# A change to a kernel

A Trainium2 kernel in raw Bass. Each change is traced through the code before it is run; then its result is given, and at the end why.

## The inputs

From the reference program:

~~~python
D_MODEL = 1024
BATCH = 1
SEQ = 256
DEPTH = 1
DEC_BATCH = 8
DEC_SEQ = 4
PAST_LEN = 1024
PAGE_SIZE = 128
MLA_HEADS = 8
MLA_NOPE = 64
MLA_ROPE = 32
MLA_V = 64
Q_LORA = 384
KV_LORA = 256
MLA_SCALE = (MLA_NOPE + MLA_ROPE) ** -0.5
DSA_HEADS = 8
DSA_KV_HEADS = 2
DSA_HEAD_DIM = 64
DSA_SCALE = DSA_HEAD_DIM ** -0.5
IDX_HEADS = 8
IDX_DIM = 64
IDX_ROPE = 32
IDX_TOPK_MAX = 256
IDX_W_SCALE = (IDX_HEADS * IDX_DIM) ** -0.5
REL_BUCKETS = 32
REL_MAX_DIST = 128
PEER_HEADS = 8
PEER_NKEYS = 128
PEER_EXPERTS = PEER_NKEYS * PEER_NKEYS
PEER_QDIM = 256
PEER_HALF = PEER_QDIM // 2
PEER_TOPK = 16
PEER_CHUNK = 256
ROPE_THETA = 10000.0
NORM_EPS = 1e-6
Q_BLOCK = 128
SPLITS = (Q_LORA, KV_LORA, MLA_ROPE, DSA_HEADS * DSA_HEAD_DIM, DSA_KV_HEADS * DSA_HEAD_DIM,
          DSA_KV_HEADS * DSA_HEAD_DIM, IDX_HEADS * IDX_DIM, IDX_DIM, IDX_HEADS)
D_IN = sum(SPLITS)
MIX_WIDTH = MLA_HEADS * MLA_V + DSA_HEADS * DSA_HEAD_DIM
kernel_name = 'hybrid_mla_dsa_peer_step'
~~~

The reference program's inputs, by name, type and shape:

~~~text
x_prompt: float32 [1, 256, 1024]
x_sample: float32 [8, 4, 1024]
cache_ckv: float32 [1, 80, 128, 256]
cache_krope: float32 [1, 80, 128, 32]
cache_k: float32 [1, 80, 128, 2, 64]
cache_v: float32 [1, 80, 128, 2, 64]
cache_kidx: float32 [1, 80, 128, 64]
page_table: int32 [8, 8]
rel_bias: float32 [32, 8]
g_attn: float32 [1, 1024]
w_in: float32 [1, 1024, 2024]
g_q: float32 [1, 384]
w_uq: float32 [1, 384, 768]
g_kv: float32 [1, 256]
w_uk: float32 [1, 256, 8, 64]
w_uv: float32 [1, 256, 8, 64]
w_out: float32 [1, 1024, 1024]
g_ffn: float32 [1, 1024]
w_pq: float32 [1, 1024, 2048]
peer_keys: float32 [1, 8, 2, 128, 128]
peer_u: float32 [1, 16384, 1024]
peer_v: float32 [1, 16384, 1024]
g_final: float32 [1024]
~~~

## The kernel

This version passes the check below. Parts that the changes do not touch are left out, as marked.

~~~python
import math
from contextlib import ExitStack
import numpy as np
import concourse.bass as bass
from concourse import mybir
F32 = mybir.dt.float32
U32 = mybir.dt.uint32
I32 = mybir.dt.int32
ALU = mybir.AluOpType
ACT = mybir.ActivationFunctionType
AX = mybir.AxisListType
DM, SEQ, NB, NT, PAST, PAGE = 1024, 256, 8, 4, 1024, 128
NPG = PAST // PAGE
NH, NOPE, ROPE, VD = 8, 64, 32, 64
QL, KVL = 384, 256
# ... lines 16 to 28 left out
SPL = [QL, KVL, ROPE, NH * HD, KG * HD, KG * HD, NH * IDX, IDX, NH]
# ... lines 30 to 32 left out
ZC = [512, 512, 512, DIN - 1536]
# ... lines 34 to 52 left out
GB, GRP, BLK, SUB = 4, 2, 256, 4
STEPS = GRP * SUB
# ... lines 55 to 59 left out
SHARES = [16 * CHOOSE, FRONT + 12 + 9 * W_PROMPT, FRONT + 3 * W_INDEX + 2 * STEPS * sum(W_MID.values())]
# ... lines 61 to 63 left out
U_PLACE, U_LAST, U_USE = [], [], []
for n in range(sum(SLOTS)):
    places = [*range(RU), *(RU + i for i, (a, b) in enumerate(U_GUESTS) if a <= n <= b)]
    last = {p: max([m for m in range(n) if U_PLACE[m] == p], default=-1) for p in places}
    U_PLACE.append(min(places, key=lambda p: (last[p], p)))
    U_LAST.append(last[U_PLACE[n]])
# ... lines 70 to 73 left out
def build(nc, inp, cst, out, scr_b, scr_d, scr_s, scr_z1, scr_z2):
    ctx = ExitStack()
    with ctx:
# ... lines 77 to 91 left out
        g_kv = sb("g_kv_sb", [128, KVL])
# ... lines 93 to 97 left out
        uk_t = sb("uk_t", [128, HR, KVL])
# ... lines 99 to 107 left out
        ckv_nat = sb("ckv_nat", [128, 3, KVL])
        v_nat = sb("v_nat", [128, 3, 128])
# ... lines 110 to 122 left out
        wflat = sb("wring", [128, NW * 8 * CW])
# ... lines 124 to 167 left out
        nat_c = [f.rearrange("p (b k c) -> p b k c", b=GB, k=2) for f in pages_f]
        kd_t = [p[:, :, :, 0:128] for p in nat_c]
        nat_v = [p[:, :, :, 128:256] for p in nat_c]
# ... lines 171 to 175 left out
        ckp_t = keys_s.rearrange("p (b c k) -> p b c k", b=GB, c=2)
# ... lines 177 to 179 left out
        part = [region(f"part{i}", 128, KVL) for i in range(SUB)]
        whole = region("whole", 128, KVL)
# ... lines 182 to 195 left out
        si = region("si", 128, 16, PTOP)
        si_u = region("si_u", 128, 16, PTOP).bitcast(U32)
        cv = region("cv", 128, NH, PTOP)
        ci = region("ci", 128, NH, PTOP).bitcast(U32)
        ca = region("ca", 128, NH, PTOP).bitcast(U32)
        ea = region("ea", 128, NH * PTOP)
        eb = region("eb", 128, NH * PTOP)
        eu = region("eu", 128, NH * PTOP).bitcast(U32)
        gt = region("gt", 128, NH, PTOP)
        q_pre = [shared[:, 2304 + 128 * i:2432 + 128 * i] for i in range(2)]
        cand = ql_f[:, 0:512].rearrange("p (h c) -> p h c", h=2)
        hot = ql_f[:, 512:1024].rearrange("p (s c) -> p s c", c=16)
        lodge = [rows_f[:, 0:4096], rows_f[:, 4096:8192], rows_f[:, 8192:12288], wflat[:, :]]
        LODGED = [[("in", 0), ("out", 0), ("pq", 1)], [("in", 1), ("out", 1), ("pq", 2)], [("in", 2), ("pq", 3)], [("in", 3)]]
        first_pq = [f[:, :].rearrange("p (k c) -> p k c", k=8) for f in (zflat, ql_f)]
        xr_f = xr[:, :, :].rearrange("p a b -> p (a b)")
        bias_df = bias_d[:, :, :].rearrange("p h k -> p (h k)")
        zs = [z, z, bias_df[0:32, 0:DIN]]
        z1_kept = xr_f[:, 0:1024]
        z2_kept = [f[:, :, :].rearrange("p a b -> p (a b)") for f in spread]
        junk = [z[:, 0:DM], shared[:, 0:DM], shared[0:32, 2 * DM:3 * DM]]
        x_root = [small[0:128, 5 + t:6 + t] for t in range(3)]
        x_in_sb = [x[0], x[1], shared[0:32, DM:2 * DM]]
        xt_in = [xt[0], rows_f[:, 12288:13312].rearrange("p (k n) -> p k n", k=8), xt_2[:, :].rearrange("p (k n) -> p k n", k=8)]
        hot_u = ql_f[0:32, 0:GU]
        relb = small[0:32, 120:128]
        bias_row = bias_df[0:NH, 0:GU]
        acc = ctx.enter_context(nc.psum_tensor("acc", [128, DM], F32))
        banks = [ctx.enter_context(nc.psum_tensor(f"bank{i}", [128, 512], F32)) for i in range(NRING)]
        bank_full = [sem(f"bank{i}_full") for i in range(NRING)]
        bank_free = [sem(f"bank{i}_free") for i in range(NRING)]
        turn = {}
        def take(pe, name):
            n = turn[name] = len(turn)
            if n >= NRING:
                pe.wait_ge(bank_free[n % NRING], n // NRING)
            return banks[n % NRING]
        def full(ins, name):
            ins.then_inc(bank_full[turn[name] % NRING], 1)
        def ready(eng, name):
            n = turn[name]
            eng.wait_ge(bank_full[n % NRING], n // NRING + 1)
            return banks[n % NRING]
        def drained(ins, name):
            ins.then_inc(bank_free[turn[name] % NRING], 1)
        def read_done(eng, name):
            n = turn[name]
            eng.wait_ge(bank_free[n % NRING], n // NRING + 1)
        class Signal:
            def __init__(self, name, steps, unit=1):
                self.sem, self.unit, self.sent = sem(name), unit, 0
                self.at = {k: i + 1 for i, k in enumerate(steps)}
            def send(self, ins, step):
                self.sent += 1
                assert self.at[step] == self.sent, (self.at, step)
                ins.then_inc(self.sem, self.unit)
            def wait(self, eng, step):
                eng.wait_ge(self.sem, self.at[step] * self.unit)
        tiles = [0, 1, 2]
        first_in = sem("first_consts_in")
        w_in_half = sem("first_half_of_w_in_0_in")
        consts_in = sem("consts_in")
        hot_in, post_in, keys_in = sem("hot_in"), sem("post_consts_in"), sem("keys_in")
        lodge_in = [sem(f"lodge{i}_in") for i in range(4)]
        first_pq_in = sem("first_pq_in")
        z1_out, z2_out, z_in = sem("z1_stored"), sem("z2_stored"), sem("z_loaded")
        small_w_in = sem("small_w_in")
        x_in = [sem(f"x{t}_in") for t in tiles]
        y_out = sem("y_stored")
        w_in_slot = [sem(f"w_slot{i}_in") for i in range(4)]
        wslots = [f.rearrange("p (k c) -> p k c", k=8) for f in (wflat[:, 0:2048], wflat[:, 2048:4096], zflat[:, :], ql_f[:, :])]
        PLACES = {(1, "out"): (0, 1, 2, 3), (1, "pq"): (0, 1, 2, 0, 1, 2, 0, 1),
                  (2, "out"): (0, 1, 2, 3), (2, "pq"): (0, 1, 2, 0, 1, 2, 0, 1)}
        CHUNKS = [(t, w, c) for t in (1, 2) for w, n in (("out", 4), ("pq", 8)) for c in range(n)]
        page_ids_in = sem("page_ids_in")
        idx_in = [sem(f"index_pages{b}_in") for b in range(2)]
        lat_in = [sem(f"latent_pages{i}_in") for i in range(3)]
        kv_in = [sem(f"kv_pages{i}_in") for i in range(3)]
        scr_d_out, scr_s_out, bias_in = sem("scratch_d_out"), sem("scratch_s_out"), sem("bias_in")
        bias_row_out = sem("bias_row_stored")
        stored_z = sem("stored_z")
        x_root_ready = Signal("x_root_ready", tiles)
        cq_ready = Signal("cq_ready", tiles)
        post_ready = Signal("post_ready", tiles)
        qrope_ready = Signal("qrope_ready", tiles)
        HG = [NH * P[1] * (t + 1) // 512 for t in (0, 1)]
        probs_ready = Signal("probs_ready", [(k, t, g) for t in (0, 1) for k in "md" for g in range(HG[t])])
        STEPS_S = [(k, e) for k in "md" for e in range(STEPS)]
        GROUPS_S = [(k, g) for k in "md" for g in range(GRP)]
        logits_sb = Signal("logits_sb", list(probs_ready.at) + STEPS_S)
        exps_ready = Signal("exps_ready", list(probs_ready.at) + STEPS_S)
        shift_ready = Signal("block_shifts_ready", GROUPS_S)
        factor_ready = Signal("block_factors_ready", GROUPS_S)
        whole_ready = Signal("whole_ready", GROUPS_S)
        queries_ready = sem("sample_queries_ready")
        relu_used = Signal("relu_used", [(t, g) for t in (0, 1) for g in range(HG[t])])
        wexp_ready = Signal("wexp_ready", [0])
        sel_ready = Signal("sel_ready", tiles)
        w_even_used = Signal("w_even_used", [c for c in CHUNKS if c[2] % 2 == 0])
        xn2_ready = Signal("xn2_ready", tiles)
        ROOTS = [("x", 0), ("x", 1), ("x", 2), ("z", 0), ("h", 0), ("z", 1), ("h", 1), ("z", 2), ("y", 0), ("h", 2), ("y", 1),
                 ("y", 2)]
        square_ready = Signal("mean_square_ready", [r for r in ROOTS if r[0] != "y"])
        root_ready = Signal("root_ready", ROOTS)
        gate_sub = sem("gate_sub")
        gate_exp = sem("gate_exp")
        slots_ready = sem("slots_ready")
        chain_v, chain_a = sem("vector_chain"), sem("scalar_chain")
        links = {"v": 0, "a": 0}
        def link(eng, ins):
            k, s = {id(nc.vector): ("v", chain_v), id(nc.scalar): ("a", chain_a)}[id(eng)]
            links[k] += 1
            ins.then_inc(s, 1)
            eng.wait_ge(s, links[k])
        def place(n):
            t, w, c = CHUNKS[n]
            return PLACES[t, w][c]
        def chunk_count(n):
            return 16 * sum(place(m) == place(n) for m in range(n + 1))
        def lodge_view(f, w, c):
            if w == "in":
                return f[:, 0:8 * ZC[c]].rearrange("p (k c) -> p k c", k=8)
            return f.rearrange("p (h k c) -> p h k c", h=2, k=8)
        def lodged(eng, w, c):
            i = [k for k in range(4) if (w, c) in LODGED[k]][0]
            eng.wait_ge(lodge_in[i], 16 * (LODGED[i].index((w, c)) + 1))
            return lodge_view(lodge[i], w, c)
        u_in = [sem(f"u{i}_in") for i in range(RU + 2)]
        v_in = [sem(f"v{i}_in") for i in range(RV)]
        dots_done = sem("dots_done")
        spread_done, sums_done = sem("spread_weights_of_quads_done"), sem("sums_of_quads_done")
        bias_s_in = sem("sample_bias_in")
        y_ready = Signal("y_ready", tiles)
        handovers = {}
        class Experts:
            def __init__(self, name, slot, lag):
                self.slot, self.lag, self.done, self.n = slot, lag, 0, 0
                self.log = handovers[name] = []
            def front(self, t):
                self.t, self.weight = t, 0
            def share(self, w):
                if self.t:
                    self.advance(w)
            def advance(self, w):
                self.weight += w
# ... lines 341 to 363 left out
        def _(pe):
# ... lines 365 to 422 left out
            def heads_part(t):
# ... lines 424 to 431 left out
                for j in range(2):
                    tr(b[:, j * 128:j * 128 + n], ckv_nat[0:n, t, j * 128:(j + 1) * 128])
# ... lines 434 to 479 left out
            def prompt(t):
# ... lines 481 to 499 left out
                            mm(o, ql_t[:, 0, h, :], ckv_t[:, 0, 0:nk], True, False)
                            mm(o, ql_t[:, 1, h, :], ckv_t[:, 1, 0:nk], False, False)
                            i = mm(o, qq_t[IDX:QKD, h, :], kk_t[IDX:QKD, 0:nk], False, True)
                        else:
                            g2 = h // HR
                            mm(o, qb_t[g2 * 64:g2 * 64 + 64, h % HR, :], kb_t[g2 * 64:g2 * 64 + 64, 0:nk], True, False)
                            i = mm(o, ident[:, :], iscore[:, 0:nk], False, True)
                    full(i, (kind, t, g))
                def probs(n, kind, g):
                    probs_ready.wait(pe, (kind, t, g))
                    b = take(pe, (kind + "pt", t, g))
                    for j in range(4):
                        i = tr(b[:, j * 128:(j + 1) * 128], s_b[n % 2][:, j * 128:(j + 1) * 128])
                    full(i, (kind + "pt", t, g))
                def attend(n, kind, g):
                    read_done(pe, (kind + "pt", t, g))
                    if kind == "m":
                        for c in range(2):
                            b = take(pe, ("ol", t, g, c))
                            for j in range(hp):
                                for k in range(t + 1):
                                    i = mm(b[:, j * 128:(j + 1) * 128], ckv_nat[:, k, c * 128:(c + 1) * 128],
                                           p_t[n % 2][:, (j * (t + 1) + k) * 128:(j * (t + 1) + k + 1) * 128],
                                           k == 0, k == t)
                            full(i, ("ol", t, g, c))
                    else:
                        b = take(pe, ("od", t, g))
                        for j in range(hp):
                            h = g * hp + j
                            for k in range(t + 1):
                                i = mm(b[(h // HR) * 64:(h // HR) * 64 + 64, j * 128:(j + 1) * 128],
                                       v_nat[:, k, (h // HR) * 64:(h // HR) * 64 + 64],
                                       p_t[n % 2][:, (j * (t + 1) + k) * 128:(j * (t + 1) + k + 1) * 128],
                                       k == 0, k == t)
                        full(i, ("od", t, g))
                logits(*steps[0])
                for n in range(2 * HG[t] + 1):
                    if n < HG[t]:
                        for r in range(TOPK_P // 8 // HG[t]):
                            share(1)
                    if n + 1 < 2 * HG[t]:
                        logits(*steps[n + 1])
                    if t == 0 and n < 2:
                        z_product(1, n)
                    if n:
                        probs(n - 1, *steps[n - 1])
                        attend(n - 1, *steps[n - 1])
                    if n == HG[t] + 1:
                        read_done(pe, ("ol", t, HG[t] - 1, 1))
                        values_up(t)
                    share(W_PROMPT)
                read_done(pe, ("uv", t))
                read_done(pe, ("od", t, HG[t] - 1))
            def sample():
                r0 = ROW0[2]
                new = slice(r0, r0 + 32)
                def group(a, g):
                    return a[:, GB * g:GB * g + GB, :].rearrange("p b q -> p (b q)")
                def index_logits(b):
                    pe.wait_ge(idx_in[b], 16 * 4 * NB)
                    for g in range(GRP):
                        k = take(pe, ("is", b, g))
                        for c in range(2):
                            i = mm(k[64 * c:64 * c + 64, :], q_idx_s[:, 2 * g + c, :], ki_t[b][:, 2 * g + c, :])
                        full(i, ("is", b, g))
                def index_sums(b):
                    read_done(pe, ("is", b, 1))
                    k = take(pe, ("ir", b))
                    for g in range(GRP):
# ... lines 569 to 577 stand in the diff
                            for c in range(2):
                                for p in range(2):
                                    i = tr(k[:, (2 * c + p) * 128:(2 * c + p + 1) * 128],
                                           nat_c[e % 3][:, q, p, c * 128:(c + 1) * 128])
                            full(i, ("pc", e, q))
                def logits(kind, e):
                    g, last = e // SUB, e % SUB == SUB - 1
                    c0 = e % SUB * BLK
                    if kind == "m":
                        read_done(pe, ("pc", e, GB - 1))
                    k = take(pe, (kind + "s", e))
                    n, o = k[:, BLK:BLK + 32], k[:, 0:BLK]
                    if kind == "m":
                        if last:
                            mm(n, ident[:, :], newmask[:, g, :], True, False)
                            for c in range(2):
                                mm(n, group(ql_s[:, c, :, :], g), ckv_t[:, c, new], False, False)
                            mm(n, group(qq_s[IDX:QKD, :, :], g), kk_t[IDX:QKD, new], False, True)
                        mm(o, q_rope_s[:, g, :], kr_t[e % 3], True, False)
                        for c in range(2):
# ... lines 598 to 610 stand in the diff
                    k = take(pe, (kind + "spt", e))
                    for p in range(2):
                        i = tr(k[:, p * 128:(p + 1) * 128], s_s[e % 2][:, p * 128:(p + 1) * 128])
                    if e % SUB == SUB - 1:
                        i = tr(k[0:32, BLK:BLK + 128], s_s[e % 2][:, BLK:BLK + 32])
                    full(i, (kind + "spt", e))
                def attend(kind, e):
# ... lines 618 to 628 stand in the diff
                def fold(kind, g):
                    whole_ready.wait(pe, (kind, g))
                    k = take(pe, (kind + "fold", g))
                    for c in range(2 if kind == "m" else 1):
                        i = tr(k[:, c * 128:(c + 1) * 128], whole[:, c * 128:(c + 1) * 128])
                    full(i, (kind + "fold", g))
                wexp_ready.wait(pe, 0)
                k = take(pe, ("wcol",))
                for g in range(GRP):
                    i = mm(k[:, g:g + 1], wexp[:, g, :], ones[:, :])
                full(i, ("wcol",))
                read_done(pe, ("ql", 2, 3))
                pe.wait_ge(queries_ready, 1)
                index_logits(0)
                k = take(pe, ("is", "new"))
                for g in range(GRP):
                    i = mm(k[:, 32 * g:32 * g + 32], group(qq_s[0:IDX, :, :], g), kk_t[0:IDX, new])
                full(i, ("is", "new"))
                share(W_INDEX)
                index_sums(0)
                share(W_INDEX)
                index_logits(1)
                index_sums(1)
                read_done(pe, ("is", "new"))
                k = take(pe, ("ir", "new"))
                for g in range(GRP):
                    i = mm(k[0:32, 0:32], rowsum[:, g, :], s_s[0][:, 32 * g:32 * g + 32], g == 0, g == 1)
                full(i, ("ir", "new"))
                share(W_INDEX)
                for kind in "md":
                    if kind == "d":
                        experts.closer(4)
                        sel_ready.wait(pe, 2)
                    transposed(kind, 0)
                    logits(kind, 0)
                    if kind == "d":
                        fold("m", 1)
                        read_done(pe, ("mfold", 1))
                        values_up(2)
                    for e in range(STEPS):
                        if e < STEPS - 1:
                            transposed(kind, e + 1)
                        share(W_MID[kind])
                        turn(kind, e)
                        if e < STEPS - 1:
                            logits(kind, e + 1)
                        attend(kind, e)
                        if e == SUB + 1:
                            fold(kind, 0)
                        share(W_MID[kind])
                fold("d", 1)
                read_done(pe, ("dfold", 1))
            def blocks_of_sample(b, half, x_k, w_k, k):
                for j in range(2):
                    g = 64 * half + 32 * j
                    i = mm(b[g:g + 32, 0:128], x_k[:, 0:32], w_k[:, j * 128:(j + 1) * 128], k == 0, k == 7)
                return i
            def wo_product(c, t):
                b = take(pe, ("wo", c, t))
                if t == 0:
                    w = lodged(pe, "out", c)
                    for k in range(8):
                        i = mm(b[:, :].rearrange("p (h c) -> p h c", h=2), mix_t[t][:, k, :], w[:, :, k, :], k == 0, k == 7)
                else:
                    for half in range(2):
                        key = (t, "out", 2 * c + half)
                        w = chunk_wait(key)
                        for k in range(8):
                            if t == 1:
# ... lines 698 to 704 left out
            def first_query_product():
                pe.wait_ge(first_pq_in, 32)
                pe.wait_ge(keys_in, 16)
                for h, part in enumerate("ab"):
                    b = take(pe, ("pq", part, 0))
# ... lines 710 to 712 left out
                    full(i, ("pq", part, 0))
                    read_done(pe, ("pq", part, 0))
# ... lines 715 to 718 left out
            def query_product(c, t):
                n = P[t]
                b = take(pe, ("pq", c, t))
                for half in range(2 if t == 2 else 0):
                    w = chunk_wait((t, "pq", 2 * c + half))
                    for k in range(8):
                        i = blocks_of_sample(b, half, xt[t][:, k, :], w[:, k, :], k)
                    if half == 0:
                        w_even_used.send(i, (t, "pq", 2 * c))
                        share(W_PQ)
                for q in range(4 if t < 2 else 0):
                    w = lodged(pe, "pq", c)[:, q // 2, :, :] if t == 0 else chunk_wait((t, "pq", 2 * c + q // 2))
# ... lines 731 to 733 left out
                    if t and q == 1:
                        w_even_used.send(i, (t, "pq", 2 * c))
                        share(W_PQ)
                full(i, ("pq", c, t))
                if t:
                    share(W_PQ)
                read_done(pe, ("pq", c, t))
# ... lines 741 to 805 left out
        def _(act):
            def copy(name, o, i, last=True, scale=1.0):
                c = A.activation(o, i, ACT.Copy, scale=scale)
                if last:
# ... lines 810 to 819 left out
            def keep_z2(c):
                b, last = ready(act, ("z2", c)), ZC[c] - 384
                copy(None, z2_kept[c][0:96, :], b[0:96, 0:128], False, x_root[2][0:96, :])
                copy(("z2", c), z2_kept[c][96:128, 0:last], b[96:128, 0:last], scale=x_root[2][96:128, :])
# ... lines 824 to 956 left out
            def sample():
                b_ = ready(act, ("wcol",))
                copy(("wcol",), wcol, b_[:, 0:GRP])
                def evacuate(e):
                    for q in range(GB):
# ... lines 962 to 965 left out
                def exps(kind, e):
# ... lines 967 to 971 left out
                    elif kind == "d":
                        ready(act, ("mspt", STEPS - 2 + e))
# ... lines 974 to 982 left out
                def outputs(kind, e):
                    k = ready(act, (kind + "spt", e))
                    last = e % SUB == SUB - 1
                    if last:
                        copy(None, pt_n[:, :], k[0:32, BLK:BLK + 128], False)
                    copy((kind + "spt", e), pt_s[e % 2][:, :], k[:, 0:BLK])
                def folded(kind, g):
                    k = ready(act, (kind + "fold", g))
                    for c in range(2):
                        qr = slice(16 * g, 16 * g + 16)
                        if kind == "m":
                            o = o_s[:, c, :, qr].rearrange("p h (b t) -> p h b t", b=GB)
                            i = free(k[:, c * 128:c * 128 + 1], (NT, NH), (32, GB), (1, NT))
                        else:
                            half = slice(c * 64, c * 64 + 64)
                            o = mix_t[2][half, 4:8, qr].rearrange("p h (b t) -> p h b t", b=GB)
                            i = free(k[half, c * 16:c * 16 + 1], (NT, HR), (32, GB), (1, NT))
# ... lines 1000 to 1002 left out
                for kind in "md":
# ... lines 1004 to 1006 left out
                    for e in range(STEPS):
                        if e == SUB:
                            factors(kind, 0)
                        if kind == "m" and e < STEPS - 1:
# ... lines 1011 to 1015 left out
                        if e < STEPS - 1:
# ... lines 1017 to 1031 left out
            def queries(c, t):
                name = ("pq", c, t)
# ... lines 1034 to 1055 left out
            for t in tiles:
# ... lines 1057 to 1086 left out
                else:
                    for h, part in enumerate("ab"):
                        b = ready(act, ("pq", part, 0))
                        copy(("pq", part, 0), qp_t[0][:, 2 * h:2 * h + 2, :], split(b[:, 0:256], 2, 128))
# ... lines 1091 to 1107 left out
        def _(dve):
# ... lines 1109 to 1160 left out
            def post(t):
# ... lines 1162 to 1169 left out
                link(V, V.tensor_copy(v_nat[0:n, t, :], zt[0:n, O_VB:O_VB + 128]))
                z_q, z_kv = zt[0:n, O_CQ:O_CQ + QL], zt[0:n, O_CKV:O_CKV + KVL]
                mean_square(z_q, QL, 0, cqn[0:n, :])
                square_ready.send(mean_square(z_kv, KVL, 1, ckv_nat[0:n, t, :]), ("z", t))
# ... lines 1174 to 1176 left out
                norm(z_kv, g_kv[0:n, :], ckv_nat[0:n, t, :], 1)
# ... lines 1178 to 1265 left out
            def sample():
# ... lines 1267 to 1279 left out
                for q in range(GB):
                    i = V.tensor_copy(q_rope_s[32 * q:32 * q + 32, :, 32 * q:32 * q + 32], qq_s[IDX:QKD, q::GB, :])
# ... lines 1282 to 1285 left out
                    drained(V.tensor_scalar(relu_s[g], k[:, :], 0.0, wcol[:, g:g + 1], ALU.max, ALU.mult), ("is", b, g))
# ... lines 1287 to 1294 left out
                def keep(kind, e):
                    w = KVL if kind == "m" else 128
# ... lines 1297 to 1305 left out
                def unite(kind, g):
                    at, w = SUB * g, KVL if kind == "m" else 128
# ... lines 1308 to 1342 left out
                def rounds():
                    for r in range(TOPK_S // 8 // STEPS):
                        link(V, V.max(small[0:32, 24:32], i_s))
                        link(V, V.match_replace(out=i_s, in_to_replace=small[0:32, 24:32], in_values=i_s, imm_value=TAKEN))
                for kind in "md":
                    greatest(kind, 0)
                    for e in range(STEPS):
# ... lines 1350 to 1352 left out
                        if e < STEPS - 1:
# ... lines 1354 to 1367 left out
            def top16(score, work, values, index, last=None):
# ... lines 1369 to 1375 left out
                if last:
                    drained(i, last)
                    read_done(dve, last)
# ... lines 1379 to 1452 left out
            for t in tiles:
# ... lines 1454 to 1477 left out
                for c in range(4):
# ... lines 1479 to 1486 left out
                    else:
                        best_keys(t, 0, 1, ("sc", "a", 0))
                        ready(dve, ("pq", "b", 0))
# ... lines 1490 to 1506 left out
        def _(pool):
# ... lines 1508 to 1516 left out
            def fetch_v(n):
                t = [k for k in tiles if n >= BASE[k]][-1]
                if n in (0, 3, 4):
                    ready(pool, {0: ("pq", 2, 0), 3: ("z", 3, 1), 4: ("pq", 3, 0)}[n])
                if n >= RV:
                    pool.wait_ge(sums_done, (n - RV) // PAIR + 1)
                nc.gpsimd.indirect_dma_start(
                    out=v_ring[n % RV], out_offset=None, in_=inp["peer_v"],
                    in_offset=bass.IndirectOffsetOnAxis(ap=eid[t][:, n - BASE[t]:n - BASE[t] + 1], axis=0)
                ).then_inc(v_in[n % RV], 16)
            for t in tiles:
                for j in range(SLOTS[t]):
# ... lines 1529 to 1531 left out
                    if n == 2:
                        ready(pool, ("pq", 1, 0))
# ... lines 1534 to 1539 left out
                    nc.gpsimd.indirect_dma_start(
                        out=u_ring[U_PLACE[n]], out_offset=None, in_=inp["peer_u"],
# ... lines 1542 to 1547 left out
        def _(sp):
            def load(o, i, s):
                sp.dma_start(o, i).then_inc(s, 16)
            def bcast(src, n):
                return bass.AP(src.tensor, src.offset, [[0, 128], [1, n]])
            sp.dma_start(x[0][:, :], inp["x_prompt"][0, 0:128, :]).then_inc(x_in[0], 16)
            load(ident[:, :], cst["ident"], first_in)
            load(g_turned[:, :], inp["g_attn"], first_in)
            post_consts = [(ropet[:, :, :], cst["rope"]), (g_q[:, :], bcast(inp["g_q"], QL)), (g_kv[:, :], bcast(inp["g_kv"], KVL)),
                           (uk_t[:, :, :], inp["w_uk"]), (w_uq[:, :, :], inp["w_uq"])]
            assert 16 * len(post_consts) == POST_IN
            consts = [(wide_c[:, :], cst["wide"]), (short_c[:, :], cst["short"]), (g_ffn[:, :], bcast(inp["g_ffn"], DM)),
                      (w_uv[:, :, :], inp["w_uv"]), (g_fin[:, :], bcast(inp["g_final"], DM))]
            assert 16 * len(consts) == CONSTS_IN
            def lodge_columns(w, c):
                i = [k for k in range(4) if (w, c) in LODGED[k]][0]
                if (w, c) == ("in", 0):
                    load(lodge[0][:, 0:2048], inp["w_in"][:, 0:2048], w_in_half)
                    load(lodge[0][:, 2048:4096], inp["w_in"][:, 2048:4096], lodge_in[0])
                elif w == "in":
                    load(lodge[i][:, 0:8 * ZC[c]], inp["w_in"][:, 4096 * c:4096 * c + 8 * ZC[c]], lodge_in[i])
                else:
                    load(lodge[i].rearrange("p (h c) -> p h c", h=2),
                         inp["w_" + w][2 * c:2 * c + 2, :, :].rearrange("h p c -> p h c"), lodge_in[i])
            def chunk(n):
                t, w, c = CHUNKS[n]
                load(wslots[place(n)].rearrange("p k c -> p (k c)"), inp["w_" + w][c, :, :], w_in_slot[place(n)])
            def chunk_used(n):
                t, w, c = CHUNKS[n]
                if c % 2 == 0:
                    w_even_used.wait(sp, CHUNKS[n])
                else:
                    ready(sp, ({"out": "wo", "pq": "pq"}[w], c // 2, t))
            page_of = []
            def chunks(t, w, first, last, ids=0):
                for c in range(first, last):
                    n = CHUNKS.index((t, w, c))
                    if w == "pq":
                        chunk_used([m for m in range(n) if place(m) == place(n)][-1])
                    chunk(n)
                    for i in range(len(page_of), len(page_of) + ids):
                        page_of.append(sp.value_load(page_sb[0:1, i:i + 1], min_val=0,
                                                     max_val=inp["cache_kv"].shape[0] - 1))
            def store_rows(t):
                n, zt = P[t], zs[t]
                post_ready.wait(sp, t)
                for name, src in (("ckv", ckv_nat[0:n, t, :]), ("kr", kk[0:n, IDX:QKD]), ("k", zt[0:n, O_KB:O_KB + 128]),
                                  ("v", zt[0:n, O_VB:O_VB + 128]), ("ki", kk[0:n, 0:IDX])):
                    o = out[name + "_p"][t * 128:(t + 1) * 128, :] if t < 2 else out[name + "_s"]
                    sp.dma_start(o, src).then_inc(stored_z, 16)
            def page(table, pg, o, arrived):
                sp.dma_start(o, table[bass.ds(pg, 1), :, :].rearrange("a p c -> p (a c)")).then_inc(arrived, 16)
            def page_id(at):
                return sp.value_load(page_sb[0:1, at], min_val=0, max_val=inp["cache_kv"].shape[0] - 1)
            def index_pages(k):
                for b in range(GB):
                    for p in range(4):
                        page(inp["cache_kidx"], page_of[b * NPG + 4 * k + p],
                             ki_t[k][b % 2 * IDX:(b % 2 + 1) * IDX, b // 2, p * PAGE:(p + 1) * PAGE], idx_in[k])
                with sp.Fori(GB // 2, NB // 2) as i:
                    for b in range(2):
                        for p in range(4):
                            page(inp["cache_kidx"], page_id(bass.ds(i * (2 * NPG) + (b * NPG + 4 * k + p), 1)),
                                 ki_f[k][b * IDX:(b + 1) * IDX, bass.ds(i * 512 + p * PAGE, PAGE)], idx_in[k])
            def step_ids(e):
                return [page_id(slice(at, at + 1)) for q in range(GB) for p in range(2)
                        for at in [(e // SUB * GB + q) * NPG + e % SUB * 2 + p]]
            def step_pages(kind, e, ids=None):
                for q in range(GB):
                    for p in range(2):
                        pg = ids[2 * q + p] if ids else page_of[q * NPG + e % SUB * 2 + p]
                        if kind == "m":
# ... lines 1620 to 1626 stand in the diff
                sp.dma_start(o, xn2[0:P[t], :]).then_inc(y_out, 16)
            lodge_columns("in", 0)
            load(relb, inp["rel_bias"], hot_in)
            load(hot_u, cst["hot"], hot_in)
            lodge_columns("in", 1)
            load(x[1][:, :], inp["x_prompt"][0, 128:256, :], x_in[1])
            load(x_in_sb[2], inp["x_sample"].rearrange("b t d -> (b t) d"), x_in[2])
            lodge_columns("in", 2)
            lodge_columns("in", 3)
            for o, i in post_consts:
                load(o, i, post_in)
            for o, i in consts:
                load(o, i, consts_in)
            load(page_sb[:, :], inp["page_table"].rearrange("(o b) p -> o (b p)", o=1), page_ids_in)
            load(keys_t[:, :, :], inp["peer_keys"], keys_in)
            def store_z2(c):
                read_done(sp, ("z2", c))
                for q in range(4):
                    m = min(128, ZC[c] - 128 * q)
                    at = 512 * c + 128 * q
                    sp.dma_start(scr_z2[:, at:at + m], z2_kept[c][32 * q:32 * q + 32, 0:m]).then_inc(z2_out, 16)
            store_rows(0)
            ready(sp, ("z", 0, 1))
            lodge_columns("out", 0)
            ready(sp, ("z", 1, 1))
            lodge_columns("out", 1)
            ready(sp, ("uv", 0))
            sp.wait_ge(stored_z, 80)
            for i in range(2):
                load(first_pq[i].rearrange("p k c -> p (k c)"), inp["w_pq"][i, :, :], first_pq_in)
            read_done(sp, ("z", 1, 1))
            sp.dma_start(scr_z1, z1_kept).then_inc(z1_out, 16)
            ready(sp, ("wo", 0, 0))
            lodge_columns("pq", 1)
            ready(sp, ("wo", 1, 0))
            lodge_columns("pq", 2)
            for c in range(4):
                store_z2(c)
            ready(sp, ("z", 2, 1))
            lodge_columns("pq", 3)
            sp.wait_ge(z1_out, 16)
            read_done(sp, ("z", 3, 1))
            sp.dma_start(z[:, 0:1024], scr_z1).then_inc(z_in, 16)
            chunks(1, "out", 0, 2)
            store_rows(1)
            ready(sp, ("uv", 1))
            sp.wait_ge(stored_z, 160)
            chunks(1, "out", 2, 4)
            sp.wait_ge(page_ids_in, 16)
            chunks(1, "pq", 0, 3, PRELOADED)
            logits_sb.wait(sp, ("d", 1, HG[1] - 1))
            sp.wait_ge(z2_out, 16 * 16)
            sp.dma_start(zs[2], scr_z2).then_inc(z_in, 16)
            chunks(1, "pq", 3, 8, PRELOADED)
            ready(sp, ("pq", 2, 1))
            index_pages(0)
            ready(sp, ("pq", 3, 1))
            index_pages(1)
            step_pages("m", 0)
            output(0)
            sp.wait_ge(dots_done, U_GUESTS[0][1] + 1)
            load(x[2][0:P[2], :], inp["x_sample"].rearrange("b t d -> (b t) d"), x_in[2])
            store_rows(2)
            sp.wait_ge(scr_s_out, 16)
            for h in range(NH):
                sp.dma_start(bias_s[h * NT:(h + 1) * NT, 0:PAST + NT],
                             bass.AP(scr_s.tensor, h * NT * WS + NT - 1, [[WS - 1, NT], [1, PAST + NT]])).then_inc(bias_s_in, 16)
            for e in range(1, SUB):
                ready(sp, ("is", e - 1, 1) if e < 3 else ("mso", 0))
                step_pages("m", e)
            for e in range(SUB, STEPS):
                ids = step_ids(e)
                ready(sp, ("mso", e - 3))
                step_pages("m", e, ids)
# ... lines 1701 to 1712 stand in the diff
            output(1)
            output(2)
            sp.wait_ge(y_out, 48)
            sp.wait_ge(stored_z, 240)
def shape_constants():
    f = np.float32
    pos = np.concatenate([np.arange(SEQ), np.tile(PAST + np.arange(NT), NB)]).astype(f)
    inv = (f(10000.0) ** (-np.arange(16, dtype=f) / f(16))).astype(f)
    ang = pos[:, None] * inv
    cos, sin = np.cos(ang).astype(f), np.sin(ang).astype(f)
    dist = np.maximum(PAST + NT - 1 - np.arange(GU), 0)
    nf = np.maximum(dist, 1).astype(f)
    large = 16 + (np.log(nf / f(16)) / f(math.log(8.0)) * f(16)).astype(np.int32)
    bucket = np.where(dist < 16, dist, np.minimum(large, REL_B - 1))
    col = np.arange(256)[None, :] - 128
    r = np.arange(32)
    b, t = r // NT, r % NT
    ht = np.arange(32) % NT
    s = np.arange(NB)
    rep = (b[:, None, None] == s[None, :, None]) & (t[:, None, None] == ht[None, None, :])
    q = np.arange(128)
    qb, qt, gr = q // 32, q % NT, np.arange(GRP)
    newmask = np.where((b[None, None, :] == GB * gr[None, :, None] + qb[:, None, None])
                       & (t[None, None, :] <= qt[:, None, None]), 0, NEG)
    rowsum = (b[None, None, :] == GB * gr[None, :, None] + qb[:, None, None]) & (t[None, None, :] == qt[:, None, None])
    fan = np.arange(32)[:, None] == q[None, :] % 32
    newmask_i = np.where((b[None, :] == b[:, None]) & (t[None, :] <= t[:, None]), 0, NEG)
    sel = np.concatenate([(np.arange(128)[:, None] % m) == np.arange(m)[None, :] for m in (32, WIDE)], 1)
    rope = np.zeros((3 * 128, 64), f)
    rope[0:288] = np.concatenate([cos, cos, -sin, sin], 1)
    tri = np.where(col <= np.arange(128)[:, None], 0, NEG)
    c = {
        "ident": np.eye(128),
        "rope": rope.reshape(3, 128, 64).transpose(1, 0, 2),
        "wide": np.concatenate([tri, sel, np.tile(np.arange(16), (128, 1)), newmask.reshape(128, -1), rowsum.reshape(128, -1),
                                np.concatenate([rep.reshape(32, -1), np.tile(fan, (1, 2)), np.zeros((64, 256))], 0),
                                np.full((128, 1), EPS)], 1),
        "short": np.concatenate([newmask_i, np.ones((32, 1))], 1),
        "hot": np.arange(REL_B)[:, None] == bucket[None, :],
    }
    return {k: np.ascontiguousarray(v, dtype=f) for k, v in c.items()}
def laid_out(inputs):
    a = {k: np.asarray(v) for k, v in inputs.items()}
    def columns(w):
        return w.reshape(8, 128, -1, CW).transpose(2, 1, 0, 3).reshape(-1, 128, 8 * CW)
    w_in = a["w_in"][0].reshape(8, 128, DIN)
    a["w_in"] = np.concatenate([w_in[:, :, 512 * c:512 * c + n].transpose(1, 0, 2).reshape(128, -1) for c, n in enumerate(ZC)], 1)
    half = NH * VD
    mixed = a["w_out"][0, half:].reshape(KG, HR, HD, DM).transpose(1, 0, 2, 3).reshape(half, DM)
    a["g_attn"] = a["g_attn"][0].reshape(8, 128).T
    a["w_out"] = columns(np.concatenate([a["w_out"][0, 0:half], mixed], 0))
    a["w_pq"] = columns(a["w_pq"][0])
    a["w_uk"] = a["w_uk"][0].reshape(KVL, HR, 128).transpose(2, 1, 0)
    a["w_uq"] = a["w_uq"][0].reshape(3, 128, -1).transpose(1, 0, 2)
    a["w_uv"] = a["w_uv"][0].reshape(2, 128, -1).transpose(1, 0, 2)
    a["peer_keys"] = a["peer_keys"][0].transpose(3, 0, 1, 2).reshape(128, 2 * NH, KEYS)
    pool = a["cache_k"].shape[1]
    a["cache_ckv"] = a["cache_ckv"][0]
    a["cache_krope"] = a["cache_krope"][0].transpose(0, 2, 1)
    a["cache_kidx"] = a["cache_kidx"][0].transpose(0, 2, 1)
    a["cache_kv"] = np.concatenate([a.pop("cache_k")[0].reshape(pool, PAGE, 128).transpose(0, 2, 1),
                                    a.pop("cache_v")[0].reshape(pool, PAGE, 128)], 2)
    return a
INPUTS = ["x_prompt", "x_sample", "cache_ckv", "cache_krope", "cache_kv", "cache_kidx", "page_table",
          "rel_bias", "g_attn", "w_in", "g_q", "w_uq", "g_kv", "w_uk", "w_uv", "w_out", "g_ffn", "w_pq", "peer_keys",
          "peer_u", "peer_v", "g_final"]
OUTPUTS = {"y_p": (SEQ, DM), "y_s": (32, DM), "ckv_p": (SEQ, KVL), "kr_p": (SEQ, ROPE), "k_p": (SEQ, 128),
           "v_p": (SEQ, 128), "ki_p": (SEQ, IDX), "ckv_s": (32, KVL), "kr_s": (32, ROPE), "k_s": (32, 128),
           "v_s": (32, 128), "ki_s": (32, IDX)}
SHAPES = [(1, SEQ, DM), (NB, NT, DM), (1, 1, SEQ, KVL), (1, 1, SEQ, ROPE), (1, 1, SEQ, KG, HD), (1, 1, SEQ, KG, HD),
          (1, 1, SEQ, IDX), (1, NB, NT, KVL), (1, NB, NT, ROPE), (1, NB, NT, KG, HD), (1, NB, NT, KG, HD),
          (1, NB, NT, IDX)]
def kernel(**inputs):
# ... lines 1786 to 1788 left out
    arrays, inp, cst, out = {}, {}, {}, {}
    laid = laid_out(inputs)
    for name in INPUTS:
        a = np.ascontiguousarray(laid[name])
        arrays[f"in_{name}"] = a
        inp[name] = nc.dram_tensor(f"in_{name}", a.shape, mybir.dt.from_np(a.dtype), kind="ExternalInput").ap()
    inp["peer_u"], inp["peer_v"] = (inp[n].rearrange("l e d -> (l e) d") for n in ("peer_u", "peer_v"))
    for name, a in shape_constants().items():
        arrays[f"const_{name}"] = a
        cst[name] = nc.dram_tensor(f"const_{name}", a.shape, F32, kind="ExternalInput").ap()
# ... lines 1799 to 1805 left out
    build(nc, inp, cst, out, scr_b, scr_d, scr_s, scr_z1, scr_z2)
    r = run(nc, [arrays], core_ids=[0])
    return tuple(r.results[0][f"out_{n}"].reshape(s) for n, s in zip(OUTPUTS, SHAPES))
~~~

## The check

Each version is built for the chip and then run in the instruction-level simulator with its race detector on. The run must end, and the outputs must be finite and agree with the reference within bounds. A version can fail by a data race, a semaphore race, a deadlock, NaN or inf, wrong values, a read of memory that it has not written, or a refusal by the build. The simulator fills memory that was never written with NaN and refuses most reads of bytes that still belong to an earlier tile. The race detector takes semaphore waits and drains, with what follows from them, as order. Queue order serves between TensorE's matmuls and transposes, except in the row-tile case below; on another engine it does not order a compute instruction's write after an earlier compute instruction's read, whatever the distance. It also counts as data races, when nothing orders them, two engines on one PSUM bank and 32-partition quadrant, reads included; two matmuls from different row tiles of one tiling mode into one bank and quadrant; and two Pool instructions in which different Q7 cores both read or both write the same 16 partitions, the cores being counted from each operand's start partition. A wait on an engine's compute instruction covers its earlier compute instructions. Most reads of SBUF or PSUM bytes last written under another tensor's name are refused, padding included.

## Change 1, to the kernel above

~~~diff
--- before.py
+++ after.py
@@ -569,9 +569,7 @@
                         i = mm(k[0:32, :], rowsum[:, g, :], relu_s[g], g == 0, g == 1)
                     full(i, ("ir", b))
                 def transposed(kind, e):
-                    if kind == "d":
-                        pe.wait_ge(kv_in[e % 3], 16 * (e // 3 + 1) * 2 * GB)
-                    else:
+                    if kind == "m":
                         pe.wait_ge(lat_in[e % 3], 32 * (e // 3 + 1) * 2 * GB)
                         for q in range(GB):
                             k = take(pe, ("pc", e, q))
@@ -598,13 +596,14 @@
                             for q in range(GB):
                                 i = mm(k[32 * q:32 * q + 32, 0:BLK], ql_s[:, c, GB * g + q, :], ckp_t[:, q, c, :], False, c == 1)
                     else:
+                        pe.wait_ge(kv_in[e % 3], 16 * (e // 3 + 1) * 2 * GB)
                         if last:
                             mm(n, rep_fan[:, 128 * g:128 * g + 128], i_bias_s[:, PAST:SK], True, False)
                             mm(n, group(qblk, g), kb_t[:, new], False, True)
                         mm(o, rep_fan[:, 128 * g:128 * g + 128], i_bias_s[:, c0:c0 + BLK], True, False)
                         for q in range(GB):
                             i = mm(k[32 * q:32 * q + 32, 0:BLK].rearrange("p (a b) -> p a b", a=2), qblk[:, GB * g + q, :],
-                                   kd_t[e % 3][:, q, :, :], False, True)
+                                   kd_t[(e + 2) % 3][:, q, :, :], False, True)
                     full(i, (kind + "s", e))
                 def turn(kind, e):
                     exps_ready.wait(pe, (kind, e))
@@ -618,11 +617,11 @@
                     last = e % SUB == SUB - 1
                     read_done(pe, (kind + "spt", e))
                     k = take(pe, (kind + "so", e))
-                    nat, own, w = (nat_c, ckv_nat, KVL) if kind == "m" else (nat_v, v_nat, 128)
+                    nat, own, w = (nat_c[e % 3], ckv_nat, KVL) if kind == "m" else (nat_v[(e + 2) % 3], v_nat, 128)
                     for p in range(2):
                         for q in range(GB):
                             i = mm(k[32 * q:32 * q + 32, 0:w], pt_s[e % 2][:, p * 128 + 32 * q:p * 128 + 32 * q + 32],
-                                   nat[e % 3][:, q, p, :], p == 0, p == 1 and not last)
+                                   nat[:, q, p, :], p == 0, p == 1 and not last)
                     if last:
                         i = mm(k[:, 0:w], pt_n[:, :], own[0:32, 2, :], False, True)
                     full(i, (kind + "so", e))
@@ -1620,7 +1619,7 @@
                             page(inp["cache_ckv"], pg, nat_c[e % 3][:, q, p, :], lat_in[e % 3])
                             page(inp["cache_krope"], pg, kr_t[e % 3][32 * q:32 * q + 32, p * PAGE:(p + 1) * PAGE], lat_in[e % 3])
                         else:
-                            page(inp["cache_kv"], pg, nat_c[e % 3][:, q, p, :], kv_in[e % 3])
+                            page(inp["cache_kv"], pg, nat_c[(e + 2) % 3][:, q, p, :], kv_in[e % 3])
             def output(t):
                 y_ready.wait(sp, t)
                 o = out["y_p"][t * 128:(t + 1) * 128, :] if t < 2 else out["y_s"]
@@ -1701,12 +1700,12 @@
             for e in range(STEPS):
                 ids = step_ids(e) if e >= SUB else None
                 if e < 3:
-                    ready(sp, ("mso", max(a for a in range(STEPS) if a % 3 == e)))
+                    ready(sp, ("mso", STEPS - 3 + e))
                 else:
                     ready(sp, ("dso", e - 3))
                 step_pages("d", e, ids)
             for c in range(3):
-                ready(sp, ("dso", STEPS - 3 + c))
+                ready(sp, ("dso", max(a for a in range(STEPS) if (a + 2) % 3 == (2, 1, 0)[c])))
                 chunks(2, "out", c, c + 1)
             chunks(2, "out", 3, 4)
             chunks(2, "pq", 0, 8)
~~~

### Trace

1. The hunks in order.
   - `transposed`: loses its "d" branch, with the `kv_in` wait.
   - `logits`, "d" arm: gains that `kv_in[e % 3]` wait, and `kd_t` is indexed by `(e + 2) % 3`.
   - `attend`: picks `nat_c[e % 3]` for "m" and `nat_v[(e + 2) % 3]` for "d".
   - `step_pages`, "d": writes `nat_c[(e + 2) % 3]` and still increments `kv_in[e % 3]`.
   - SP "d" loop: the first three waits become `mso` 5, 6, 7.
   - SP final loop: the waits before `chunks(2, "out", c, c + 1)` go through the tuple `(2, 1, 0)`.

2. Slots by hand. `STEPS = GRP * SUB` is 8.
   - The "m" steps 0..7 use slots 0,1,2,0,1,2,0,1, so the last "m" readers are step 6 (slot 0), step 7 (slot 1) and step 5 (slot 2).
   - The "d" steps 0..7 now use slots 2,0,1,2,0,1,2,0, so the last "d" readers are step 7 (slot 0), step 5 (slot 1) and step 6 (slot 2).
   - Before the change the "d" steps ended with step 6 in slot 0, step 7 in slot 1 and step 5 in slot 2.

3. Can the removed wait leave a "d" read ahead of its data? `transposed("d", e)` now emits nothing. The first PE read of the "d" pages is `kd_t[(e + 2) % 3]` in `logits`, and `pe.wait_ge(kv_in[e % 3], 16 * (e // 3 + 1) * 2 * GB)` stands before it. Eight pages of 16 make 128 per step. Step 0 waits for 128 on sem 0, step 3 for 256, step 6 for 384; step 7 waits for 384 on sem 1. `attend("d", e)` comes later on PE and reads the same slot. Writer and both readers use `(e + 2) % 3`, so the data agrees as well as the order.

4. Can two "d" steps mix on one `kv_in` semaphore? Steps 0 and 3 share sem 0. Step 3's pages are issued after `ready(sp, ("dso", 0))`, and that product follows PE's wait for the full 128. Increments of different "d" steps in flight together therefore belong to different semaphores. The same holds for 4 after 1 and 7 after 4.

5. Does a "d" load overwrite "m" pages still in use? Step 0 writes slot 2 after `mso` 5, step 1 slot 0 after `mso` 6, step 2 slot 1 after `mso` 7. Those are exactly the last "m" readers from step 2. The transposes of such a step precede its `attend` on PE, and PE's order puts them before its completion. Step 3 reuses slot 2 after `dso` 0, step 4 slot 0 after `dso` 1, step 7 slot 0 after `dso` 4. Every refill is covered.

6. Could the earlier first wait cause a stall? SP reaches `mso` 5, then 6, then 7, while PE produces them from "m" pages already requested in the preceding SP loop. PE's first "d" logits needs only the load behind `mso` 5. No cycle appears.

7. The final loop. `max(a ... if (a + 2) % 3 == (2, 1, 0)[c])` gives:
   - c=0: `a % 3 == 0`, so 6.
   - c=1: `(a + 2) % 3 == 1`, so `a % 3 == 2`, so 5.
   - c=2: `a % 3 == 1`, so 7.

   SP runs its waits in sequence, so chunk 1 is issued after `dso` 6 and `dso` 5, not after `dso` 7. At that point slots 2 and 1 are free, but slot 0 is still due to be read by `attend("d", 7)`.

8. Which slot does each chunk's place share? The definition of `pages_f` is left out, so the printed waits must show it. `PLACES[(2, "out")]` is `(0, 1, 2, 3)`, and `wslots` 0, 1, 2 are `wflat[:, 0:2048]`, `wflat[:, 2048:4096]` and `zflat`. The old loop loaded chunk 0 after `dso` 5, when steps 6 and 7 still had slots 0 and 1; so chunk 0 can overlap only slot 2. It loaded chunk 1 after `dso` 6, when step 7 still had slot 1; so chunk 1 cannot overlap slot 1. The tuple's claim that place 1 matches slot 1 contradicts the passing order.

9. Is the rest of the map supported elsewhere? `index_pages(0)` starts after `("pq", 2, 1)`. The prompt pq chunks take places 0,1,2,0,1,2,0,1, so the last place-2 chunk is 5, used in that product; `ki_t[0]` fits place 2. Page step 1 waits for `("is", 0, 1)`, the reader of `ki_t[0]`, and so slot 1 fits place 2. Page step 2 waits for `("is", 1, 1)`, the reader of `ki_t[1]`, which together with step 8 puts slot 2 in place 0. Slot 0 is left for place 1. The map is then chunk 0, 1, 2 to slots 2, 0, 1, which also explains the old waits 5, 6, 7 exactly.

10. Following chunk 1. SP writes `wflat[:, 2048:4096]` once `dso` 6 is full. PE's `attend("d", 7)` reads `nat_v[(7 + 2) % 3]`, slot 0, after `("dso", 6)` is signalled and after its own `read_done(pe, ("dspt", 7))`. Is there another wait between them? `chunks` calls `chunk_used` only for `pq`, so the "out" load goes straight to `chunk(n)`. The `dso` 5 wait is already met. Nothing orders the DMA write after those reads of `attend("d", 7)`. The Trainium skill on DMA gives the completion semaphore as the ordering that an author has; here no wait covers these readers at all.

11. Chunk 0 waits for step 6, the last reader of slot 2, and chunk 2 for step 7. Those two are covered under the map of step 9.

12. The ring rotation itself closes at every refill. The final hand-over to the weight chunks has slots 0 and 1 exchanged, so chunk 1 may be loaded over value pages of "d" step 7. The detector needs only the missing order; wrong attention values would be the later consequence. The remaining doubt is the unprinted `pages_f`, inferred from consistent waits. The forecast is a data race in SBUF.

Verdict before the run: it fails with a data race (chance of passing: 10 in 100).

### Result

The version failed with a data race.

~~~text
RaceCondition: Single-core race (core 0)
READ(wring) without proper synchronization with prior op WRITE(wring) that updates w_slot1_in to 80, but this READ only waited on w_slot1_in >= 64. The prior op is SDMA packets on HWDGE queue of SP (qSPDynamicHW) engines 0,1,2,3,4,5,6,7,8,9,10,11,12,13,14,15 (#344 on engine 0).
Prior Instruction I-12139 :  SP DMACopy wait:S[bank3_full]>=37 out=[dt.float32@wring_set+2048:[[4096, 128], [1, 2048]]] in=[dt.float32@in_w_out_set+262144:[[2048, 128], [1, 2048]]] queue=qSPDynamicHW mode=Copy oob_is_err=True cce_op=AluOpType.bypass single_packet=False ant_dge_precooked=True  update:S[w_slot1_in]+=16
Current Instruction I-2589 :  PE Matmult wait:S[bank3_free]>=37 out=[dt.float32@bank3_set:[[512, 32], [1, 128]]] in=[dt.float32@wring_set+2176:[[4096, 128], [1, 128]], dt.float32@shared_set+2880:[[4800, 128], [1, 32]]] start_tensor_calc=True stop_tensor_calc=False tile_size=(128, 32) tile_position=(0, 0) 
~~~

## Trying a fix

Steps 7 to 10 found it. The write at `wring_set+2048`, source offset 262144, is chunk 1, raising `w_slot1_in` to 80. The read at `wring_set+2176` is `attend("d", 7)` on slot 0's values. The tuple must be `(2, 0, 1)`, making chunk 1 wait for `dso` 7.

~~~diff
--- before.py
+++ after.py
@@ -1706,5 +1706,5 @@
                 step_pages("d", e, ids)
             for c in range(3):
-                ready(sp, ("dso", max(a for a in range(STEPS) if (a + 2) % 3 == (2, 1, 0)[c])))
+                ready(sp, ("dso", max(a for a in range(STEPS) if (a + 2) % 3 == (2, 0, 1)[c])))
                 chunks(2, "out", c, c + 1)
             chunks(2, "out", 3, 4)
~~~

The waits become `dso` 6, 7, 5, so chunk 1 is issued only after the last slot 0 reader; chunks 0 and 2 also follow their slots' last readers. Every `dso` product precedes the sample's output products on PE, so no wait cycle appears. The message's addresses confirm place 1 for slot 0; places 0 and 2 rest on the earlier waits. A different fault hidden by this one is the remaining risk. Chance of passing: 93 in 100.

The patched version passed the check.

The pass confirms that `(2, 0, 1)` supplies the missing order; the patched version was not run on a chip. It cures the fault and keeps the rotation. Chunk 2's own wait, `dso` 5, stands behind 6 and 7, so its load is issued after both. The forecast's order of `dso` before the output products on PE, and its places 0 and 2, rest on left-out lines.

## Why change 1 failed

Memory that passes from one engine's use to another's needs a wait that covers its last reader. The simulator's race detector takes semaphore waits as order, and SP's waits for `dso` 6 and 5 say nothing of `attend("d", 7)`. In the kernel before the change, step 6 was slot 0's last reader, and `dso` 6 sufficed.

The chip could give wrong values too (not run): the Trainium skill's architecture page says that engines synchronize only through semaphores, and no wait covers this pair, so weights can replace values before they are read.

The trace in hindsight. Steps 7 to 10 decided it, and they hold. Steps 8 and 9 rest on inference, since the definition of `pages_f` is left out. The message settles slot 0 in place 1. Slot 1 in place 2 and slot 2 in place 0 are not named by it, but the patched version's waits agree with them. The refills of steps 4 and 5 stand unchanged in the patched version, which passed.

To carry over. When a ring of page slots is rotated, recompute each slot's last reader and match it, through the bytes actually shared, to the wait before whatever reuses that memory next; slot numbers and weight places need not coincide.
